# A change to a kernel

A Trainium2 kernel in Tile for eight cores. Each change is traced through the code before it is run; then its result is given, and at the end why.

## The inputs

From the reference program:

~~~python
D_MODEL = 1024
BATCH = 1
SEQ = 256
DEPTH = 2
HEAD_DIM = 64
FOX_HEADS = 8
SB_HEADS = 8
DIFF_HEADS = 4
DIFF_VDIM = 2 * HEAD_DIM
FOX_WIDTH = FOX_HEADS * HEAD_DIM
SB_WIDTH = SB_HEADS * HEAD_DIM
DIFF_QK_WIDTH = DIFF_HEADS * 2 * HEAD_DIM
DIFF_V_WIDTH = DIFF_HEADS * DIFF_VDIM
BRANCH_WIDTH = 512
N_BRANCHES = 3
Q_BLOCK = 128
FFN_DIM = 3584
N_EXPERTS = 8
TOP_K = 2
RMS_EPS = 1e-6
ALIBI_MAX_BIAS = 8.0
N_DENSE = (DEPTH + 1) // 2
N_MOE = DEPTH // 2
SPLIT_SIZES = (FOX_WIDTH, FOX_WIDTH, FOX_WIDTH, FOX_HEADS,
               SB_WIDTH, SB_WIDTH, SB_WIDTH,
               DIFF_QK_WIDTH, DIFF_QK_WIDTH, DIFF_V_WIDTH,
               N_BRANCHES * D_MODEL)
IN_DIM = sum(SPLIT_SIZES)
kernel_name = 'hybrid_fox_stickbreak_diffattn_moe_block'
_drawn_inputs = setup_float32
def setup_float32(seed: int = 0) -> dict:
    key = jax.random.key(0)
    ks = jax.random.split(key, 20)
    f32 = jnp.float32
    def nrm(k, shape, s):
        return jax.random.normal(k, shape, f32) * s
    return {
        'x': nrm(ks[0], (BATCH, SEQ, D_MODEL), 1.0),
        'c': nrm(ks[1], (BATCH, D_MODEL), 1.0),
        'w_ada': nrm(ks[2], (DEPTH, 2, D_MODEL, 3 * D_MODEL), D_MODEL ** -0.5),
        'b_ada': nrm(ks[3], (DEPTH, 2, 3 * D_MODEL), 0.01),
        'norm_g': 1.0 + nrm(ks[4], (DEPTH, 4, D_MODEL), 0.02),
        'w_in': nrm(ks[5], (DEPTH, D_MODEL, IN_DIM), D_MODEL ** -0.5),
        'fox_f_bias': 2.0 + nrm(ks[6], (DEPTH, FOX_HEADS), 0.5),
        'diff_lambda': nrm(ks[7], (DEPTH, 4, HEAD_DIM), 0.1),
        'diff_subln_g': 1.0 + nrm(ks[8], (DEPTH, DIFF_VDIM), 0.02),
        'w_branch': nrm(ks[9], (DEPTH, N_BRANCHES, BRANCH_WIDTH, D_MODEL), BRANCH_WIDTH ** -0.5),
        'w_out': nrm(ks[10], (DEPTH, D_MODEL, D_MODEL), D_MODEL ** -0.5),
        'ffn_w_gate': nrm(ks[11], (N_DENSE, D_MODEL, FFN_DIM), D_MODEL ** -0.5),
        'ffn_w_up': nrm(ks[12], (N_DENSE, D_MODEL, FFN_DIM), D_MODEL ** -0.5),
        'ffn_w_down': nrm(ks[13], (N_DENSE, FFN_DIM, D_MODEL), FFN_DIM ** -0.5),
        'moe_router': nrm(ks[14], (N_MOE, D_MODEL, N_EXPERTS), D_MODEL ** -0.5),
        'moe_w_gate': nrm(ks[15], (N_MOE, N_EXPERTS, D_MODEL, FFN_DIM), D_MODEL ** -0.5),
        'moe_w_up': nrm(ks[16], (N_MOE, N_EXPERTS, D_MODEL, FFN_DIM), D_MODEL ** -0.5),
        'moe_w_down': nrm(ks[17], (N_MOE, N_EXPERTS, FFN_DIM, D_MODEL), FFN_DIM ** -0.5),
    }
def setup_float32(seed=0):
    import zlib
    import numpy as np
    out = dict(_drawn_inputs(seed))
    spreads = {}
    factors = {}
    for name, (base, spread) in spreads.items():
        noise = np.random.default_rng([zlib.crc32(name.encode()), seed]).standard_normal(out[name].shape)
        drawn = base * np.exp(spread * noise) if base else spread * noise
        out[name] = __import__('jax').numpy.asarray(drawn.astype(out[name].dtype))
    for name, factor in factors.items():
        out[name] = (out[name] * factor).astype(out[name].dtype)
    return out
def setup_inputs():
    return {k: jnp.asarray(v).astype(jnp.bfloat16) for k, v in setup_float32(0).items()}
~~~

## The kernel

This version passes the check below. Parts that the changes do not touch are left out, as marked.

~~~python
import math
from concourse import mybir
import concourse.bass as bass
from concourse.masks import make_identity
from concourse.dve_ops import TENSOR_MUL_SAT
BF = mybir.dt.bfloat16
HF = mybir.dt.float16
F32 = mybir.dt.float32
AF = mybir.ActivationFunctionType
OP = mybir.AluOpType
AX = mybir.AxisListType
C8 = ("core_a", "core_b", "hbm")
G = [list(range(8))]
D = 1024
S = 256
# ... lines 16 to 18 left out
I32 = mybir.dt.int32
U32 = mybir.dt.uint32
ET = mybir.EngineType
# ... lines 22 to 34 left out
def kernel(tc, ins, outs):
# ... lines 36 to 41 left out
    def wload(o, i):
# ... lines 43 to 54 left out
        last.append((ins_, cost))
# ... lines 56 to 59 left out
    PE, ACT, DVE = nc.tensor, nc.scalar, nc.vector
    WA, WB, WC = 8, 10, 4
    act = ACT.activation
    def table(f):
        ACT.preload_act_table(f)
    def exp_table():
        ACT.preload_act_table_set("natural_log_exp_and_others")
    with tc.sbuf_pool(name="const", bufs=1) as cp, tc.sbuf_pool(name="wgt", bufs=1) as wp, \
            tc.sbuf_pool(name="act", bufs=1) as ap, tc.sbuf_pool(name="sm", bufs=1) as sp, \
            tc.psum_pool(name="ps", bufs=1) as pp, \
            tc.manual_schedule(engines={ET.PE, ET.Activation, ET.DVE}):
        crow = cp.tile([8, 128], BF, name="crow")
# ... lines 72 to 89 stand in the diff
            wada[l, h] = t
        load_ada(0, 0)
        wload(x_sb[:, 1], ins["x"][0].rearrange("(t p) d -> p t d", p=128)[:, 1])
        nc.sync.dma_start(out=prow[8:72, :], in_=ins["norm_g"].rearrange("l n (k p) -> (l n k) p", p=128))
        nc.sync.dma_start(out=prow[72:84, :], in_=ins["b_ada"].rearrange("l h (t p) -> (l h t) p", p=128))
        nc.sync.dma_start(out=prow[84:86, :], in_=ins["diff_subln_g"][:, :])
        nc.sync.dma_start(out=dlam[:], in_=ins["diff_lambda"].rearrange("l a b -> (l a b)").unsqueeze(0).broadcast_to([128, 512]).rearrange("p (l a b) -> p l a b", l=2, a=4))
        xo = ap.tile([32, D], BF, name="xo", tag="at")
        fb = cp.tile([128, 2], BF, name="fb")
        for l in range(2):
            nc.sync.dma_start(out=fb[:, l:l + 1], in_=ins["fox_f_bias"][l, bass.ds(pid_sp, 1)].unsqueeze(0).broadcast_to([128, 1]))
        identb = cp.tile([128, 128], BF, name="identb")
        make_identity(nc, identb[:])
        ident = cp.tile([128, 128], HF, name="ident")
        make_identity(nc, ident[:])
        def const(name, dt, v, n=128):
            t = cp.tile([128, n], dt, name=name)
            DVE.memset(t[:], v)
            return t
        def sel(t, step, op, fill, base, cm):
            nc.gpsimd.affine_select(out=t[:], in_=t[:], pattern=[[step, t.shape[-1]]], compare_op=op, fill=fill, base=base, channel_multiplier=cm)
        eps = const("eps", F32, 1e-6, 1)
        ones = const("ones", HF, 1.0)
        oneD = const("oneD", BF, 1.0 / D)
        twoD = const("twoD", BF, 2.0 / D)
        cmask = const("cmask", HF, 0.0)
        smask = const("smask", HF, 0.0)
        ntri = const("ntri", F32, -1.0)
# ... lines 118 to 124 stand in the diff
        for i in range(2):
            DVE.memset(sgs[i][:], 0.0)
            DVE.memset(ats[3 + i][:], 0.0)
        sel(big, -1, OP.is_ge, NEG, 128, 1)
        sl = ap.tile([128, 4, 256], F32, name="sl", tag="oe")
        nc.gpsimd.iota(sl[:, 0, :], pattern=[[1, 256]], base=0, channel_multiplier=0, allow_small_or_imprecise_dtypes=True)
        sel(pctri, 1, OP.is_ge, 0.0, 0, -1)
        sel(cmask, -1, OP.is_ge, NEG, 0, 1)
        sel(smask, 1, OP.is_gt, NEG, 0, -1)
        sel(ntri, -1, OP.is_ge, 0.0, 0, 1)
        sel(tris, 1, OP.is_gt, 0.0, 0, -1)
        iota = cp.tile([128, 512], HF, name="iota")
# ... lines 137 to 148 stand in the diff
            hdp = pid_sp // 2
            sl_ = slots[f"mix{l}"]
            o = [0]
            def part(n, k):
                o[0] += n
                return sl_[:, o[0] - n:o[0]].rearrange("p (k f) -> p k f", k=k)
            t2 = part(3072, 8)
            t1 = part(3072, 8)
# ... lines 157 to 159 left out
            to = part(1024, 1)[:, 0, :]
# ... lines 161 to 180 left out
            wload(to, ins["w_out"][l])
            W[l] = (t1, t2, tf, t3, tb, tb2, to)
        def load_ffn(gsrc, usrc, dsrc, nm):
            sl_ = slots.pop(f"ffn{nm}", None) or slot(f"ffn{nm}")
# ... lines 185 to 201 left out
        pc_ = pp.tile([128, 1024], BF, name="ppar", tag="bank5")
        PE.transpose(pc_[:, 0:8], crow[:], identb[0:8, 0:8])
        c_sb = cp.tile([128, 8], F32, name="c_sb")
        DVE.tensor_copy(c_sb[:], pc_[:, 0:8])
        cs = cp.tile([128, 8], F32, name="cs")
        act(cs[:], c_sb[:], AF.Exp, scale=-1.0)
        DVE.tensor_scalar_add(cs[:], cs[:], 1.0)
        DVE.reciprocal(cs[:], cs[:])
        DVE.tensor_tensor(cs[:], cs[:], c_sb[:], op=OP.mult)
        csil = cp.tile([128, 8, 2], BF, name="csil")
        DVE.tensor_copy(csil[:, :, 0], cs[:])
        DVE.tensor_tensor(csil[:, :, 1], cs[:], csil[:, :, 0], op=OP.subtract)
        ppar2 = pp.tile([128, 1024], BF, name="ppar2", tag="bank6")
        PE.transpose(ppar2[:, 0:128], prow[:], identb[:])
        par = cp.tile([128, 128], F32, name="par")
# ... lines 217 to 220 left out
        identf = cp.tile([8, 8], F32, name="identf")
        DVE.tensor_copy(identf[:], ident[0:8, 0:8])
        iotaz = cp.tile([128, 512], BF, name="iotaz")
        DVE.memset(iotaz[:], 0.0)
        def ada_mm(ps, i, l, h):
            w = wada[l, h]
            for t in range(3):
                for k in range(8):
                    PE.matmul(ps[:, 6 * i + 2 * t:6 * i + 2 * t + 2], w[:, k, 128 * t:128 * t + 128], csil[:, k, :], start=(k == 0), stop=(k == 7))
        def exchange(*parts):
            dsts = [p[0] for p in parts]
            with tc.collective(replica_groups=G, shared_outs=dsts, sems=len(parts)) as cc:
                sems = list(cc.sems)
                inc = [cc.remote_dma_broadcast_einops(d, s_, remote_sem=r, **{kind: pat}) for (d, s_, kind, pat), r in zip(parts, sems)]
                for d, r, n in zip(dsts, sems, inc):
                    cc.wait_inc(r, n, acquire=[d])
        def gather(dst, src, pattern):
            exchange((dst, src, "repeat", pattern))
# ... lines 239 to 245 stand in the diff
            act(rs0[:, t:t + 1], ss[:, t:t + 1], AF.Ln, scale=1.0 / D, bias=eps[:])
            act(rs0[:, t:t + 1], rs0[:, t:t + 1], AF.Exp, scale=-0.5)
            DVE.tensor_scalar_mul(xh[:, t, :], x_sb[:, t, :], rs0[:, t:t + 1])
        psa = pp.tile([128, 512], F32, name="ada00", tag="bank7")
        ada_mm(psa, 0, 0, 0)
        ar = cp.tile([128, 3], F32, name="adar00")
        DVE.tensor_reduce(ar[:], psa[:, 0:6].rearrange("p (t a) -> p t a", a=2), axis=AX.X, op=OP.add)
        m0 = cp.tile([128, 3], F32, name="m0")
        DVE.tensor_tensor(m0[:], ar[:], bada[:, 0, :], op=OP.add)
        M0 = cp.tile([128, 24], F32, name="M0")
# ... lines 256 to 258 left out
        pxt = [pp.tile([128, 4, 256], HF, name=f"xt{b}", tag=f"bank{b}") for b in range(3)]
        for t in range(2):
            for k in range(8):
                PE.transpose(pxt[XB[k]][:, k % 4, 128 * t:128 * t + 128], xh[:, t, 128 * k:128 * k + 128], ident[:])
# ... lines 263 to 266 left out
        mb = cp.tile([128, 256], HF, name="mb")
        DVE.tensor_tensor(mb[:], big[:, bass.ds(128 - half * 128, 256)], sl[:].rearrange("p a b -> p (a b)")[:, bass.ds(hd * 256, 256)], op=OP.add)
        def prep(l, h):
            m = mods[l, h]
            A = cp.tile([128, 8], F32, name=f"A{l}{h}")
            DVE.tensor_scalar_add(A[:], m[:, 8:16], 1.0)
            DVE.tensor_tensor(A[:], A[:], gall[:, l, 2 * h, :], op=OP.mult)
            GG = cp.tile([128, 8], F32, name=f"GG{l}{h}")
            DVE.tensor_tensor(GG[:], m[:, 16:24], gall[:, l, 2 * h + 1, :], op=OP.mult)
            return A, m[:, 0:8], GG
        mp = {(0, 0): prep(0, 0)}
        nlam = cp.tile([128, 2], F32, name="nlam")
        hT = ap.tile([128, 8, S], HF, name="hT0", tag="hev", bufs=2)
        A, B, _ = mp[0, 0]
        for k in range(8):
            src = pxt[XB[k]][:, k % 4, :]
            if XB[k] != 1:
                DVE.tensor_scalar(hT[:, k, :], src, A[:, k:k + 1], B[:, k:k + 1], op0=OP.mult, op1=OP.add)
            else:
                act(hT[:, k, :], src, AF.Identity, scale=A[:, k:k + 1], bias=B[:, k:k + 1])
        nfb = cp.tile([128, 2], F32, name="nfb")
        DVE.tensor_scalar_mul(nfb[:], fb[:], -1.0)
        for l in range(2):
            lam_init = 0.8 - 0.6 * math.exp(-0.3 * l)
            pr = sp.tile([128, 2, 64], F32, name="pr")
            dv = dlam[:, l].rearrange("p (a b) f -> p a b f", b=2)
            DVE.tensor_tensor(pr[:], dv[:, :, 0, :], dv[:, :, 1, :], op=OP.mult)
            s2 = sp.tile([128, 2], F32, name="s2")
            DVE.tensor_reduce(s2[:], pr[:], axis=AX.X, op=OP.add)
# ... lines 296 to 298 left out
        xT = cp.tile([128, 8, 32], F32, name="xT")
        sxx = cp.tile([128, 32], F32, name="sxx")
        msm = cp.tile([128, 3, 3], F32, name="msm")
        M3 = cp.tile([128, 3, 24], F32, name="M3")
        rout32 = cp.tile([128, 8, 8], F32, name="rout32")
        rB = cp.tile([8, 1], F32, name="rB")
        def small_setup():
            pt = pp.tile([128, 1024], BF, name="xot", tag="bank6")
            for k in range(8):
                PE.transpose(pt[:, 32 * k:32 * k + 32], xo[:, 128 * k:128 * k + 128], identb[0:32, 0:32])
            DVE.tensor_copy(xT[:].rearrange("p k t -> p (k t)"), pt[:, 0:256])
# ... lines 310 to 316 stand in the diff
                PE.matmul(st[:, 0:32], oneD[:], sq[:, k, :], start=(k == 0), stop=(k == 7))
            DVE.tensor_copy(sxx[:], st[:, 0:32])
        def later_mods():
            ps = pp.tile([128, 512], F32, name="adas", tag="bank7")
            for i, (l, h) in enumerate([(0, 1), (1, 0), (1, 1)]):
                ada_mm(ps, i, l, h)
            r = cp.tile([128, 9], F32, name="adarr")
            DVE.tensor_reduce(r[:], ps[:, 0:18].rearrange("p (t a) -> p t a", a=2), axis=AX.X, op=OP.add)
            DVE.tensor_tensor(msm[:].rearrange("p a t -> p (a t)"), r[:], bada[:, 1:4, :].rearrange("p a t -> p (a t)"), op=OP.add)
            MM = cp.tile([128, 8, 9], F32, name="MM")
# ... lines 327 to 330 left out
                mods[a] = M3[:, i, :]
            mp[0, 1] = prep(0, 1)
        def bk(v):
            return v.unsqueeze(2).broadcast_to([128, 8, 32])
        def bt(v):
            return v.unsqueeze(1).broadcast_to([128, 8, 32])
        def rsqrt_ms(o, i):
            act(o, i, AF.Ln, bias=eps[:])
# ... lines 339 to 345 stand in the diff
            st = pp.tile([128, 512], F32, name="st", tag="bank7")
            for k in range(8):
# ... lines 348 to 356 stand in the diff
                    PE.matmul(st2[:, 32:64], oneD[:], sgg[:, k, :], start=(k == 0), stop=(k == 7))
                for k in range(8):
                    PE.matmul(st2[:, 64:96], twoD[:], xy[:, k, :], start=(k == 0), stop=(k == 7))
            if nxt is None:
                rsqrt_ms(r[:], st[:, 0:32])
                DVE.tensor_tensor(yg[:], yg[:], bt(r[:]), op=OP.mult)
                DVE.tensor_tensor(xT[:], xT[:], yg[:], op=OP.add)
                return
# ... lines 365 to 368 left out
            if early:
                A, B, _ = mp[nxt]
                DVE.tensor_tensor(xa[:], xT[:], bk(A[:]), op=OP.mult)
                DVE.tensor_tensor(ya_[:], yg[:], bk(A[:]), op=OP.mult)
            q = sp.tile([128, 32], F32, name="qs")
            DVE.tensor_tensor(q[:], st2[:, 32:64], r[:], op=OP.mult)
            DVE.tensor_tensor(q[:], q[:], st2[:, 64:96], op=OP.add)
            DVE.tensor_tensor(q[:], q[:], r[:], op=OP.mult)
            DVE.tensor_tensor(q[:], q[:], sxx[:], op=OP.add)
            r2 = sp.tile([128, 32], F32, name="rstd2")
            rsqrt_ms(r2[:], q[:])
            if early:
                DVE.tensor_tensor(ya_[:], ya_[:], bt(r[:]), op=OP.mult)
                DVE.tensor_tensor(xa[:], xa[:], ya_[:], op=OP.add)
            else:
                DVE.tensor_tensor(yg[:], yg[:], bt(r[:]), op=OP.mult)
                DVE.tensor_tensor(xT[:], xT[:], yg[:], op=OP.add)
                later_prep(MM)
                A, B, _ = mp[nxt]
                DVE.tensor_tensor(xa[:], xT[:], bk(A[:]), op=OP.mult)
            lga = None
            if nxt == (1, 1):
                pl = pp.tile([128, 512], F32, name="pl", tag="bank6")
                for k in range(8):
# ... lines 393 to 404 stand in the diff
                lga = sp.tile([8, 8, 32], F32, name="lga")
                parts.insert(0, (lga[:], lgo[:], "repeat", "R p t -> S p R t"))
            exchange(*parts)
            if early:
                DVE.tensor_tensor(yg[:], yg[:], bt(r[:]), op=OP.mult)
                DVE.tensor_tensor(xT[:], xT[:], yg[:], op=OP.add)
            else:
                mp[1, 0] = prep(1, 0)
                mp[1, 1] = prep(1, 1)
                prb = pp.tile([128, 512], F32, name="prb", tag="bank6")
                for k in range(8):
                    PE.matmul(prb[0:8, 0:1], rout32[:, k, :], M3[:, 2, k:k + 1], start=(k == 0), stop=(k == 7))
# ... lines 417 to 419 left out
            warm(warms[1])
            own_squares()
            warm(warms[0])
            return ev, lga
        def reduce_y(yacc, between=None, warms=0):
            yb = ap.tile([128, 8, 8, 32], HF, name="yb")
            for i in range(4):
                eng = DVE.tensor_copy if i % 2 == 0 else ACT.copy
                eng(yb[:].rearrange("p s k t -> p k s t")[:, 2 * i:2 * i + 2], yacc[i][:].rearrange("p (k s t) -> p k s t", k=2, t=32))
            yr = ap.tile([128, 8, 256], HF, name="yr")
            parts = [(yr[:], yb[:].rearrange("p s k t -> p s (k t)"), "rearrange", "R p S f -> S p R f")]
            res = None
            if between is not None:
                res, part = between()
                parts.append(part)
# ... lines 435 to 437 left out
            warm(warms)
            py = pp.tile([128, 512], F32, name="pyr", tag="bank6")
            for r in range(8):
                PE.matmul(py[:, 0:256], ident[:], yr[:, r, :], start=(r == 0), stop=(r == 7))
            return py[:, 0:256], res
        def accs():
            return [pp.tile([128, 512], F32, name=f"yacc{i}", tag=f"bank{2 + i}") for i in range(4)]
        def mixer(l, hT):
            t1, t2, tf, t3, tb, tb2, to = W[l]
            lam_init = 0.8 - 0.6 * math.exp(-0.3 * l)
            def bank(b, name, dt=F32):
                return pp.tile([128, 512 if dt == F32 else 1024], dt, name=name, tag=f"bank{b}")
            def acc(o, lhs, rhs):
                for k in range(8):
                    PE.matmul(o, lhs(k), rhs(k), start=(k == 0), stop=(k == 7))
            def mm(o, a, b, start=False, stop=False):
                PE.matmul(o, a, b, start=start, stop=stop, skip_group_check=True)
            def hk(k):
                return hT[:, k, :]
            pf = bank(7, "pf")
            for t in range(2):
                acc(pf[:, t:t + 1], lambda k: hT[:, k, 128 * t:128 * t + 128], lambda k: tf[:, k, :])
            pd = bank(2, "pd")
# ... lines 461 to 463 left out
            DVE.tensor_scalar(f1[:], pf[:, 0:2], -1.0, nfb[:, l:l + 1], op0=OP.mult, op1=OP.add)
# ... lines 465 to 469 left out
            DVE.scalar_tensor_tensor(sf[:], f1[:], 0.0, f2[:], op0=OP.max, op1=OP.add)
# ... lines 471 to 473 left out
            nsf = sp.tile([128, 4, 128], HF, name="nsf")
            DVE.tensor_copy(nsf[:], sfh[:].rearrange("p a t -> p (a t)").unsqueeze(2).broadcast_to([128, 4, 128]))
            dq = sp.tile([128, 128], HF, name="dq")
            DVE.tensor_scalar_mul(dq[:], pd[:, bass.ds(half * 128, 128)], 0.125)
            dk = sp.tile([128, 256], HF, name="dk")
            ACT.copy(dk[:], pd[:, 256:512])
            pq = bank(0, "pq")
            acc(pq[:, 0:256], lambda k: t1[:, k, 0:128], hk)
            qT = sp.tile([128, 256], HF, name="qT")
            DVE.tensor_scalar_mul(qT[:], pq[:, 0:256], 0.125)
            pD = [bank(5 + j, f"pD{j}") for j in range(2)]
            for j in range(2):
                mm(pD[j][:, 0:256], dq[64 * j:64 * j + 64, :], dk[64 * j:64 * j + 64, :], start=True)
            for j in range(2):
                mm(pD[j][:, 0:256], ident[:], mb[:], stop=True)
# ... lines 489 to 492 left out
            for j in range(2):
                DVE.tensor_reduce(mx[:, 2 + j:3 + j], pD[j][:, 0:256], axis=AX.X, op=OP.max, negate=True)
            acc(pq[:, 256:512], lambda k: t1[:, k, 128:256], hk)
            kT = sp.tile([128, 256], HF, name="kT")
            for j in range(2):
                act(pde[:, j, :], pD[j][:, 0:256], AF.Exp, bias=mx[:, 2 + j:3 + j], accum_out=sm[:, 2 + j:3 + j])
            DVE.tensor_copy(kT[:], pq[:, 256:512])
            pv = bank(1, "pv")
            acc(pv[:, 0:128], lambda k: hT[:, k, 0:128], lambda k: t2[:, k, 256:384])
            DVE.reciprocal(rc[:, 2:4], sm[:, 2:4])
            DVE.tensor_tensor(rc[:, 3:4], rc[:, 3:4], nlam[:, l:l + 1], op=OP.mult)
            dgd = sp.tile([128, 2, 128], HF, name="dgd")
            for j in range(2):
                DVE.tensor_scalar_mul(dgd[:, j, :], ident[:], rc[:, 2 + j:3 + j])
            pz = bank(4, "pz")
            mm(pz[:, 0:256], kT[64:128, 0:128], qT[64:128, 0:256], start=True)
            mm(pz[:, 256:384], kT[64:128, 128:256], qT[64:128, 128:256])
            pS = bank(3, "pS")
            mm(pS[:, 0:128], qT[0:64, 0:128], kT[0:64, 0:128], start=True)
            mm(pS[:, 128:384], qT[0:64, 128:256], kT[0:64, 0:256])
            mm(pz[:, 0:128], ident[:], smask[:])
            mm(pz[:, 256:384], ident[:], smask[:])
            mm(pS[:, 0:128], ident[:], cmask[:])
            mm(pS[:, 256:384], ident[:], cmask[:])
            for a in range(2):
                mm(pS[:, 0:128], nsf[:, 2 * a, :], pctri[:])
                mm(pS[:, 128:256], nsf[:, 2 * a, :], pctri[:])
                mm(pS[:, 256:384], nsf[:, 2 * a, :], ones[:])
                mm(pS[:, 256:384], nsf[:, 2 * a + 1, :], pctri[:], stop=(a == 1))
            az = sp.tile([128, 384], F32, name="az")
            act(az[:], pz[:, 0:384], AF.Abs)
            act(az[:], az[:], AF.Exp, scale=-1.0)
            act(az[:], az[:], AF.Ln, bias=1.0)
            acc(pv[:, 128:256], lambda k: hT[:, k, 128:256], lambda k: t2[:, k, 256:384])
            DVE.tensor_reduce(mx[:, 0:1], pS[:, 0:128], axis=AX.X, op=OP.max, negate=True)
            DVE.tensor_reduce(mx[:, 1:2], pS[:, 128:384], axis=AX.X, op=OP.max, negate=True)
            pvs = bank(7, "pvs")
            acc(pvs[:, 0:128], lambda k: hT[:, k, 0:128], lambda k: t1[:, k, 256:384])
            pTd = bank(2, "pTd")
# ... lines 532 to 534 left out
            vd = sp.tile([128, 2, 128], HF, name="vd")
            DVE.tensor_copy(vd[:].rearrange("p a b -> p (a b)"), pv[:, 0:256])
            eTd = sp.tile([128, 256], HF, name="eTd")
            DVE.tensor_copy(eTd[:], pTd[:, 0:256])
            acc(pvs[:, 128:256], lambda k: hT[:, k, 128:256], lambda k: t1[:, k, 256:384])
            spz = sp.tile([128, 384], F32, name="spz")
            DVE.scalar_tensor_tensor(spz[:], pz[:, 0:384], 0.0, az[:], op0=OP.max, op1=OP.add)
# ... lines 542 to 544 left out
            pod = bank(5, "pod")
            for c in range(2):
                mm(pod[:, 0:128], eTd[:, 128 * c:128 * c + 128], vd[:, c, :], start=(c == 0), stop=(c == 1))
            mm(pz[:, 0:256], ntri[:], spz[:, 0:256])
            mm(pz[:, 128:256], none[:], spz[:, 256:384])
            mm(pz[:, 256:384], ntri[:], spz[:, 256:384], stop=True)
            vs = sp.tile([128, 2, 128], HF, name="vs")
            ACT.copy(vs[:].rearrange("p a b -> p (a b)"), pvs[:, 0:256])
            DVE.reciprocal(rc[:, 0:2], sm[:, 0:2])
            dgf = sp.tile([128, 2, 128], HF, name="dgf")
            for j in range(2):
                DVE.tensor_scalar_mul(dgf[:, j, :], ident[:], rc[:, j:j + 1])
# ... lines 557 to 559 left out
            pTf = bank(3, "pTf")
# ... lines 561 to 572 left out
            po = bank(6, "po")
            mm(po[0:64, 0:256], vs[:, 0, 0:64], eT[:, 0:256], start=True)
            mm(po[0:64, 128:256], vs[:, 1, 0:64], eT[:, 256:384], stop=True)
            pot = bank(1, "pot", HF)
            PE.transpose(pot[:, 0:128], odn[:], ident[:])
            mm(po[64:128, 0:256], vs[:, 0, 64:128], ae[:, 0:256], start=True)
            mm(po[64:128, 128:256], vs[:, 1, 64:128], ae[:, 256:384], stop=True)
            od = sp.tile([128, 128], HF, name="od")
            DVE.tensor_scalar(od[:], pot[:, 0:128], subgf[:, l:l + 1], 1.0 - lam_init, op0=OP.mult, op1=OP.mult)
# ... lines 582 to 587 left out
            pgA = bank(0, "pgA")
            pgB = bank(7, "pgB")
            gm = ap.tile([128, 1536], F32, name="gm", tag="gm")
            gs = gm[:, 0:768]
            mg = gm[:, 768:1536].rearrange("p (a b) -> p a b", a=3)
# ... lines 593 to 597 left out
            pb2 = bank(1, "pb2")
            for h4 in range(4):
                PE.matmul(pb2[:, 0:256], tb2[:, h4, :], oed[:, 2 * h4:2 * h4 + 2, :], start=(h4 == 0), stop=(h4 == 3))
            DVE.tensor_tensor(mg[:, 2, :], pb2[:, 0:256], gs[:, 512:768], op=OP.mult)
            pb0 = bank(4, "pb0")
            pb1 = bank(2, "pb1")
            for r in range(8):
                PE.matmul(pb0[:, 0:256], tb[0:64, r, :], oe[0:64, r, :], start=(r == 0), stop=(r == 7))
                PE.matmul(pb1[:, 0:256], tb[64:128, r, :], oe[64:128, r, :], start=(r == 0), stop=(r == 7))
# ... lines 607 to 613 stand in the diff
                PE.matmul(ya[j // 2][:, 256 * (j % 2):256 * (j % 2) + 256], to[:, 128 * j:128 * j + 128], mb_[:], start=True, stop=True)
            return ya
        ffnw = load_ffn(ins["ffn_w_gate"][0], ins["ffn_w_up"][0], ins["ffn_w_down"][0], "f")
        ya = mixer(0, hT)
        load_mixer(1)
        moew = [load_ffn(ins["moe_w_gate"][0, e], ins["moe_w_up"][0, e], ins["moe_w_down"][0, e], f"m{e}") for e in range(8)]
        py, MM = reduce_y(ya, later_mods, warms=2)
        hh, _ = chain(py, 0, 0, (0, 1), MM, warms=(3, WB))
        table(AF.Silu)
        ya = accs()
        at = ap.tile([128, 4, S], HF, name="at", tag="at")
        wt, wd = ffnw
        def fdown(f):
            p0 = 64 if f == 3 else 0
            for j in range(8):
                PE.matmul(ya[j // 2][:, 256 * (j % 2):256 * (j % 2) + 256], wd[p0:128, f, 128 * j:128 * j + 128], at[p0:128, f, :],
                          start=(f == 0 and j % 2 == 0), stop=(f == 3), skip_group_check=True)
        for f in range(4):
            pg = pp.tile([128, 512], F32, name="pgu", tag=f"bank{f % 2}")
# ... lines 633 to 639 stand in the diff
                fdown(f - 1)
        fdown(3)
        exp_table()
        py, _ = reduce_y(ya, warms=WA)
        hT, _ = chain(py, 0, 1, (1, 0), warms=(3, WB))
        ya = mixer(1, hT)
        py, _ = reduce_y(ya, warms=WA)
        hh, lga = chain(py, 1, 0, (1, 1), warms=(3, WB))
        def clear(e):
            nc.gpsimd.memset(moew[e][1][0:64, 3, :], 0.0)
        gu = [pp.tile([128, 512], F32, name=f"gu{i}", tag=f"bank{i}") for i in range(2)]
        ya = accs()
        for i in range(2):
# ... lines 653 to 669 stand in the diff
        mi = sp.tile([128, 2, 8], U32, name="mi")
        for t in range(2):
            DVE.max(m8[:, t, :], lg[:, t, :])
            DVE.max_index(mi[:, t, :], m8[:, t, :], lg[:, t, :])
        z2 = sp.tile([128, 2], F32, name="z2")
        DVE.tensor_tensor(z2[:], m8[:, :, 1], m8[:, :, 0], op=OP.subtract)
        act(z2[:], z2[:], AF.Exp)
        table(AF.Silu)
        mf = sp.tile([128, 2, 2], F32, name="mf")
        DVE.tensor_copy(mf[:], mi[:, :, 0:2])
        iob = iota8[:].unsqueeze(1).broadcast_to([128, 2, 8])
        isk = [sp.tile([128, 2, 8], HF, name=f"is{a}") for a in range(2)]
        for a in range(2):
# ... lines 683 to 695 stand in the diff
        poss = sp.tile([128, 24], F32, name="poss")
        DVE.scalar_tensor_tensor(slot1[:].rearrange("p a b -> p (a b)"), pos[:, 0:16], 1.0, mk2, op0=OP.add, op1=OP.mult)
        why = "at most 256 tokens choose an expert"
# ... lines 699 to 709 stand in the diff
            c = cnt[ET.PE][e]
            PE.move_shape([PE.shape_register(e)], [[(1, c)]])
            c = cnt[ET.Activation][e]
            ACT.move_shape([ACT.shape_register(e), ACT.shape_register(8 + e)], [[(1, c)], [(1, c), (256, 2)]])
            c = cnt[ET.DVE][e]
            DVE.move_shape([DVE.shape_register(e), DVE.shape_register(8 + e)], [[(1, c), (256, 2)], [(1, c)]])
        def dmm(e, o, w, r, **k):
            g = PE.shape_register(e)
            PE.matmul(o.shape_from_register(g), w, r.shape_from_register(g), skip_group_check=True, **k)
        hTg = {}
# ... lines 720 to 732 stand in the diff
                if q == 0:
                    g = DVE.shape_register(e)
                    DVE.tensor_copy(o.shape_from_register(g), i_.shape_from_register(g))
                else:
                    g = ACT.shape_register(8 + e)
                    act(o.shape_from_register(g), i_.shape_from_register(g), AF.Copy)
# ... lines 739 to 775 stand in the diff
            for t in range(2):
                for s_ in range(4):
                    PE.transpose(pcs[:, 256 * s_ + 128 * t:256 * s_ + 128 * t + 128], pcx[0][:, t, 0, 128 * s_:128 * s_ + 128], ident[:])
            ACT.copy(Cmb[:].rearrange("p a b -> p (a b)"), pcs[:])
        yT = [ap.tile([128, 4, 768], HF, name=f"yT{i}", tag=["oe", "gm"][i]) for i in range(2)]
        def gateup(e, f):
            i = (4 * e + f) % 2
            for j in range(2):
                for k in range(8):
                    dmm(e, gu[i][:, 256 * j:256 * j + 256], moew[e][0][:, k, j, FT[f]:FT[f] + 128], hTg[e][:, k, :], start=(k == 0), stop=(k == 7))
# ... lines 786 to 792 left out
        def down(e, f):
            r = ats[3 + e % 2] if f == 3 else ats[f]
            for j in range(8):
                dmm(e, ya[j // 2][:, 256 * (j % 2):256 * (j % 2) + 256], moew[e][1][:, f, 128 * j:128 * j + 128], r[:],
                    start=(f == 0 and j % 2 == 0), stop=(f == 3))
            if f == 3:
                for q in range(4):
                    o = yT[q // 2][:, 2 * (q % 2):2 * (q % 2) + 2, bass.ds(off[e], 256)]
                    (DVE.tensor_copy if q < 2 else nc.scalar.copy)(o, ya[q][:].rearrange("p (a b) -> p a b", a=2))
        def slots_to_rows(s_):
            pt = pp.tile([128, 1024], HF, name="yst", tag=f"bank{[6, 7, 0, 1][s_]}")
# ... lines 804 to 819 stand in the diff
                combine_cols(i // 4 - 2)
            if i == 15:
# ... lines 822 to 838 stand in the diff
            to_tokens(s_)
# ... lines 840 to 852 stand in the diff
        ov = out[0].rearrange("(r t) (q f) -> q t r f", t=32, q=4)
        for q in range(4):
            (nc.sync if q % 2 == 0 else nc.scalar).dma_start(out=ov[q], in_=oall[32 * q:32 * q + 32])
~~~

## The check

Each version is built for the chip and then run in the instruction-level simulator with its race detector on. The run must end, and the outputs must be finite and agree with the reference within bounds. A version can fail by a data race, a semaphore race, a deadlock, NaN or inf, wrong values, a read of memory that it has not written, or a refusal by the build. The simulator fills memory that was never written with NaN and refuses most reads of bytes that still belong to an earlier tile. Tile gives a tile its slot at its first write; tiles of one tag take their slots in the order in which the code first writes them, while other ready work may be reordered; a deadlock over slots is found when the kernel is built.

## Change 1, to the kernel above

~~~diff
--- before.py
+++ after.py
@@ -72,18 +72,20 @@
         nc.sync.dma_start(out=crow[:], in_=ins["c"].rearrange("o (k p) -> (o k) p", p=128))
         prow = cp.tile([128, 128], BF, name="prow")
         DVE.memset(prow[:], 0.0)
-        dlam = cp.tile([128, 2, 4, 64], BF, name="dlam")
+        dlam = sp.tile([128, 2, 4, 64], BF, name="dlam", tag="nsf")
         rout = cp.tile([128, 8, 8], BF, name="rout")
         exp_table()
         x_sb = ap.tile([128, 2, D], BF, name="x_sb", tag="yr")
         wload(x_sb[:, 0], ins["x"][0].rearrange("(t p) d -> p t d", p=128)[:, 0])
         def slot(nm):
-            return wp.tile([128, 12288], BF, name=nm, tag="big", bufs=5)
+            return wp.tile([128, 11784], BF, name=nm, tag="big", bufs=6)
         wada = {}
-        slots = {n: slot(n) for n in ("adas", "mix0", "ffnf", "mix1", "ffnm0")}
+        slots = {n: slot(n) for n in ("adas", "mix0", "ffnf", "mix1", "ffnm0", "ffnm1")}
         adas = slots["adas"]
+        wada00 = ap.tile([128, 3072], BF, name="wada00", tag="gm")
         def load_ada(l, h):
-            t = adas[:, 3072 * (2 * l + h):3072 * (2 * l + h) + 3072].rearrange("p (k f) -> p k f", k=8)
+            i = 2 * l + h - 1
+            t = (adas[:, 3072 * i:3072 * i + 3072] if i >= 0 else wada00[:]).rearrange("p (k f) -> p k f", k=8)
             src = ins["w_ada"][l, h].rearrange("(k p) f -> p k f", p=128)
             for q in range(4):
                 wload(t[:, 2 * q:2 * q + 2], src[:, 2 * q:2 * q + 2])
@@ -118,7 +120,7 @@
         none = const("none", F32, -1.0)
         pctri = const("pctri", HF, 1.0)
         tris = const("tris", HF, 1.0)
-        big = ap.tile([128, 384], F32, name="big", tag="gm")
+        big = ap.tile([128, 384], F32, name="big", tag="az")
         DVE.memset(big[:], 0.0)
         sgs = [ap.tile([128, 256], BF, name=f"sgs{i}") for i in range(2)]
         ats = [ap.tile([128, 256], BF, name=f"ats{i}") for i in range(5)]
@@ -137,12 +139,13 @@
         nc.gpsimd.iota(iota[:], pattern=[[1, 512]], base=1, channel_multiplier=0, allow_small_or_imprecise_dtypes=True)
         iota8 = cp.tile([128, 8], F32, name="iota8")
         nc.gpsimd.iota(iota8[:], pattern=[[1, 8]], base=0, channel_multiplier=0, allow_small_or_imprecise_dtypes=True)
-        def warm(n, w=512):
+        def warm(n, w=512, bank=0):
             if n:
-                t = pp.tile([128, 512], F32, name="warm", tag="bank0")
+                t = pp.tile([128, 512], F32, name="warm", tag=f"bank{bank}")
                 for _ in range(n):
                     PE.matmul(t[:, 0:w], ident[:], iotaz[:, 0:w], start=True, stop=True)
-        nc.gpsimd.memset(slots["ffnm0"][0:64, 7168 + 3072:7168 + 4096], 0.0)
+        for n in ("ffnm0", "ffnm1"):
+            nc.gpsimd.memset(slots[n][0:64, 7168 + 3072:7168 + 4096], 0.0)
         W = {}
         def load_mixer(l):
             wi = ins["w_in"][l].rearrange("(k p) f -> p k f", p=128)
@@ -239,7 +242,7 @@
         mods = {}
         ss = cp.tile([128, 2], F32, name="ss")
         rs0 = cp.tile([128, 2], F32, name="rs0")
-        junk = ap.tile([128, D], F32, name="junk", tag="P")
+        junk = ap.tile([128, D], F32, name="junk", tag="hev", bufs=2)
         xh = ap.tile([128, 2, D], HF, name="xh", tag="yb")
         for t in range(2):
             act(junk[:], x_sb[:, t, :], AF.Square, accum_out=ss[:, t:t + 1])
@@ -310,7 +313,7 @@
             own_squares()
             DVE.tensor_copy(rout32[:], rout[:])
         def own_squares():
-            sq = sp.tile([128, 8, 32], BF, name="sqx")
+            sq = sp.tile([128, 8, 32], BF, name="sqx", tag="vd")
             act(sq[:], xT[:], AF.Square)
             st = pp.tile([128, 512], F32, name="stx", tag="bank7")
             for k in range(8):
@@ -339,7 +342,7 @@
             act(o, o, AF.Exp, scale=-0.5)
         def chain(yps, l, h, nxt, MM=None, warms=(0, 0)):
             y3 = yps.rearrange("p (k t) -> p k t", t=32)
-            sqy = sp.tile([128, 8, 32], BF, name="sqy")
+            sqy = sp.tile([128, 8, 32], BF, name="sqy", tag="kT")
             act(sqy[:], y3, AF.Square)
             yg = sp.tile([128, 8, 32], F32, name="yg")
             DVE.tensor_tensor(yg[:], y3, bk(mp[l, h][2][:]), op=OP.mult)
@@ -348,9 +351,9 @@
                 PE.matmul(st[:, 0:32], oneD[:], sqy[:, k, :], start=(k == 0), stop=(k == 7))
             r = sp.tile([128, 32], F32, name="rstd")
             if nxt is not None:
-                xy = sp.tile([128, 8, 32], BF, name="xy")
+                xy = sp.tile([128, 8, 32], BF, name="xy", tag="dk")
                 DVE.tensor_tensor(xy[:], xT[:], yg[:], op=OP.mult)
-                sgg = sp.tile([128, 8, 32], BF, name="sgg")
+                sgg = sp.tile([128, 8, 32], BF, name="sgg", tag="qT")
                 act(sgg[:], yg[:], AF.Square)
                 st2 = pp.tile([128, 512], F32, name="st2", tag="bank1")
                 for k in range(8):
@@ -393,12 +396,12 @@
                     PE.matmul(pl[0:8, 0:32], rout32[:, k, :], xa[:, k, :], start=(k == 0), stop=(k == 7))
             hx = sp.tile([128, 8, 32], F32, name="hx", tag="yga")
             DVE.tensor_tensor(hx[:], xa[:], bt(r2[:]), op=OP.mult)
+            hm = sp.tile([128, 8, 32], HF, name="hm", tag="vs")
+            DVE.tensor_tensor(hm[:], hx[:], bk(B), op=OP.add)
             if nxt == (1, 1):
                 lgo = sp.tile([8, 32], F32, name="lgo")
                 DVE.tensor_tensor(lgo[:], pl[0:8, 0:32], r2[0:8, :], op=OP.mult)
                 DVE.tensor_scalar_add(lgo[:], lgo[:], rB[:])
-            hm = sp.tile([128, 8, 32], HF, name="hm")
-            DVE.tensor_tensor(hm[:], hx[:], bk(B), op=OP.add)
             ev = ap.tile([128, 8, S], HF, name="hev", tag="hev", bufs=2)
             parts = [(ev[:].rearrange("p k (r t) -> p k r t", t=32), hm[:], "repeat", "R p k t -> S p k R t")]
             if nxt == (1, 1):
@@ -607,7 +610,7 @@
             DVE.tensor_tensor(mg[:, 0, :], pb0[:, 0:256], gs[:, 0:256], op=OP.mult)
             DVE.tensor_tensor(mg[:, 0, :], mg[:, 0, :], mg[:, 2, :], op=OP.add)
             DVE.tensor_tensor(mg[:, 1, :], pb1[:, 0:256], gs[:, 256:512], op=OP.mult)
-            mb_ = sp.tile([128, 256], HF, name="mgb")
+            mb_ = sp.tile([128, 256], HF, name="mgb", tag="eTd")
             DVE.tensor_tensor(mb_[:], mg[:, 0, :], mg[:, 1, :], op=OP.add)
             ya = accs()
             for j in range(8):
@@ -633,7 +636,7 @@
             for j in range(2):
                 for k in range(8):
                     PE.matmul(pg[:, 256 * j:256 * j + 256], wt[:, k, j, FT[f]:FT[f] + 128], hh[:, k, :], start=(k == 0), stop=(k == 7))
-            sg = sp.tile([128, 256], F32, name="sg", bufs=2)
+            sg = sp.tile([128, 256], F32, name="sg", tag=["az", "spz"][f % 2])
             act(sg[:], pg[:, 0:256], AF.Silu)
             DVE.tensor_tensor(at[:, f, :], sg[:], pg[:, 256:512], op=OP.mult)
             if f > 0:
@@ -653,17 +656,14 @@
             DVE.memset(gu[i][:], 0.0)
         for q in range(4):
             ACT.copy(ya[q][:], iotaz[:])
+        warm(4, bank=6)
         prt = pp.tile([128, 512], F32, name="prt", tag="bank7")
         lgf = lga[:].rearrange("p r t -> p (r t)")
         for t in range(2):
             PE.transpose(prt[:, 8 * t:8 * t + 8], lgf[:, 128 * t:128 * t + 128], identf[:])
         hTok = ap.tile([128, 2, D], HF, name="hTok", tag="yr")
         ptk = [pp.tile([128, 1024], HF, name="ptk", tag=f"bank{6 + t}") for t in range(2)]
-        for t in range(2):
-            for k in range(8):
-                PE.transpose(ptk[t][:, 128 * k:128 * k + 128], hh[:, k, 128 * t:128 * t + 128], ident[:])
-        for t, q in ((0, 0), (0, 1), (1, 0)):
-            ACT.copy(hTok[:, t, 512 * q:512 * q + 512], ptk[t][:, 512 * q:512 * q + 512])
+        warm(4, bank=6)
         lg = sp.tile([128, 2, 8], F32, name="lg")
         DVE.tensor_copy(lg[:].rearrange("p a b -> p (a b)"), prt[:, 0:16])
         m8 = sp.tile([128, 2, 8], F32, name="m8")
@@ -683,13 +683,17 @@
             DVE.tensor_tensor(isk[a][:], iob, mf[:, :, a:a + 1].broadcast_to([128, 2, 8]), op=OP.is_equal)
         mk = sp.tile([128, 2, 8], HF, name="mk")
         DVE.tensor_tensor(mk[:], isk[0][:], isk[1][:], op=OP.add)
-        DVE.tensor_copy(hTok[:, 1, 512:1024], ptk[1][:, 512:1024])
         pos = gu[1]
         mk2 = mk[:].rearrange("p a b -> p (a b)")
         PE.matmul(pos[:, 16:24], ones[:], mk[:, 0, :], start=True, stop=False, skip_group_check=True)
         PE.matmul(pos[:, 16:24], ones[:], mk[:, 1, :], start=False, stop=False, skip_group_check=True)
         PE.matmul(pos[:, 0:16], tris[:], mk2, start=False, stop=False, skip_group_check=True)
         PE.matmul(pos[:, 8:16], ones[:], mk[:, 0, :], start=False, stop=True, skip_group_check=True)
+        for t in range(2):
+            for k in range(8):
+                PE.transpose(ptk[t][:, 128 * k:128 * k + 128], hh[:, k, 128 * t:128 * t + 128], ident[:])
+        ACT.copy(hTok[:, 0, 0:512], ptk[0][:, 0:512])
+        ACT.copy(hTok[:, 0, 512:1024], ptk[0][:, 512:1024])
         ci = sp.tile([1, 8], I32, name="ci")
         DVE.tensor_scalar_max(ci[:], pos[0:1, 16:24], 1.0)
         slot1 = sp.tile([128, 2, 8], F32, name="slot1")
@@ -699,11 +703,14 @@
         cnt = {}
         for eng in (ET.PE, ET.Activation):
             _, cnt[eng] = nc.values_load_multi_w_load_instructions(ci[0:1, :], engines=[eng], min_val=1, max_val=256, skip_runtime_bounds_check_because=why)
-        P = ap.tile([128, 8, 2, 256], BF, name="P", tag="P")
+        P = {}
         def onehot(e):
+            P[e] = ap.tile([128, 2, 256], BF, name="P", tag="P", bufs=2)
             for t in range(2):
-                DVE.tensor_scalar(P[:, e, t, :], iota[:, 0:256], slot1[:, t, e:e + 1], None, op0=OP.is_equal)
+                DVE.tensor_scalar(P[e][:, t, :], iota[:, 0:256], slot1[:, t, e:e + 1], None, op0=OP.is_equal)
         onehot(0)
+        DVE.tensor_copy(hTok[:, 1, 0:512], ptk[1][:, 0:512])
+        DVE.tensor_copy(hTok[:, 1, 512:1024], ptk[1][:, 512:1024])
         DVE.tensor_copy(poss[:], pos[:, 0:24])
         _, cnt[ET.DVE] = nc.values_load_multi_w_load_instructions(ci[0:1, :], engines=[ET.DVE], min_val=1, max_val=256, skip_runtime_bounds_check_because=why)
         def shapes(e):
@@ -720,13 +727,13 @@
         def gather_e(e, h_):
             if h_ == 0:
                 shapes(e)
-                hTg[e] = ap.tile([128, 8, 256], BF, name="hTg", tag="hTg", bufs=2)
+                hTg[e] = ap.tile([128, 8, 256], BF, name="hTg", tag="hev", bufs=2)
             for q in range(2):
                 gp = pp.tile([128, 512], F32, name="gp", tag=f"bank{6 + q}")
                 k0 = 4 * h_ + 2 * q
                 for c in range(2):
                     for t in range(2):
-                        dmm(e, gp[:, 256 * c:256 * c + 256], hTok[:, t, 128 * (k0 + c):128 * (k0 + c) + 128], P[:, e, t, :],
+                        dmm(e, gp[:, 256 * c:256 * c + 256], hTok[:, t, 128 * (k0 + c):128 * (k0 + c) + 128], P[e][:, t, :],
                             start=(c == 0 and t == 0), stop=(t == 1))
                 o = hTg[e][:, k0:k0 + 2, :]
                 i_ = gp[:].rearrange("p (a b) -> p a b", a=2)
@@ -739,37 +746,42 @@
         gather_e(0, 0)
         gather_e(0, 1)
         onehot(1)
-        w12 = sp.tile([128, 2, 2], F32, name="w12")
-        wd_ = sp.tile([128, 2], F32, name="wden")
-        DVE.tensor_scalar_add(wd_[:], z2[:], 1.0)
-        DVE.reciprocal(w12[:, 0, :], wd_[:])
-        DVE.tensor_tensor(w12[:, 1, :], w12[:, 0, :], z2[:], op=OP.mult)
-        ca = sp.tile([128, 16], F32, name="ca")
-        cb = sp.tile([128, 16], F32, name="cbb")
-        DVE.memset(ca[:, 0:8], 0.0)
-        DVE.memset(cb[:, 0:8], 0.0)
-        DVE.tensor_copy(ca[:, 8:16], poss[:, 16:24])
-        DVE.tensor_tensor(cb[:, 8:16], ca[:, 8:16], ca[:, 7:15], op=OP.add)
-        DVE.tensor_tensor(ca[:, 8:16], cb[:, 8:16], cb[:, 6:14], op=OP.add)
-        DVE.tensor_tensor(cb[:, 8:16], ca[:, 8:16], ca[:, 4:12], op=OP.add)
-        oi = sp.tile([1, 8], I32, name="oi")
-        DVE.tensor_scalar_min(oi[:], cb[0:1, 7:15], 512.0)
-        _, off = nc.values_load_multi_w_load_instructions(oi[0:1, :], engines=[ET.Activation, ET.DVE], min_val=0, max_val=512, skip_runtime_bounds_check_because="clamped to 512 above")
-        pse = sp.tile([128, 2, 8], F32, name="pse")
-        DVE.scalar_tensor_tensor(pse[:], poss[:, 0:16].rearrange("p (a b) -> p a b", a=2), 1.0, cb[:, 7:15].unsqueeze(1).broadcast_to([128, 2, 8]), op0=OP.add, op1=OP.add)
-        ps12 = sp.tile([128, 2, 2], F32, name="ps12")
-        for a in range(2):
-            pm = sp.tile([128, 2, 8], F32, name="pm")
-            DVE.tensor_tensor(pm[:], pse[:], isk[a][:], op=OP.mult)
-            DVE.tensor_reduce(ps12[:, a, :], pm[:], axis=AX.X, op=OP.add)
-        Cmb = ap.tile([128, 4, 256], HF, name="Cmb", tag="hev", bufs=2)
+        off = []
+        def packing():
+            w12 = sp.tile([128, 2, 2], F32, name="w12")
+            wd_ = sp.tile([128, 2], F32, name="wden")
+            DVE.tensor_scalar_add(wd_[:], z2[:], 1.0)
+            DVE.reciprocal(w12[:, 0, :], wd_[:])
+            DVE.tensor_tensor(w12[:, 1, :], w12[:, 0, :], z2[:], op=OP.mult)
+            ca = sp.tile([128, 16], F32, name="ca")
+            cb = sp.tile([128, 16], F32, name="cbb")
+            DVE.memset(ca[:, 0:8], 0.0)
+            DVE.memset(cb[:, 0:8], 0.0)
+            DVE.tensor_copy(ca[:, 8:16], poss[:, 16:24])
+            DVE.tensor_tensor(cb[:, 8:16], ca[:, 8:16], ca[:, 7:15], op=OP.add)
+            DVE.tensor_tensor(ca[:, 8:16], cb[:, 8:16], cb[:, 6:14], op=OP.add)
+            DVE.tensor_tensor(cb[:, 8:16], ca[:, 8:16], ca[:, 4:12], op=OP.add)
+            oi = sp.tile([1, 8], I32, name="oi")
+            DVE.tensor_scalar_min(oi[:], cb[0:1, 7:15], 512.0)
+            _, o_ = nc.values_load_multi_w_load_instructions(oi[0:1, :], engines=[ET.Activation, ET.DVE], min_val=0, max_val=512, skip_runtime_bounds_check_because="clamped to 512 above")
+            pse = sp.tile([128, 2, 8], F32, name="pse")
+            DVE.scalar_tensor_tensor(pse[:], poss[:, 0:16].rearrange("p (a b) -> p a b", a=2), 1.0, cb[:, 7:15].unsqueeze(1).broadcast_to([128, 2, 8]), op0=OP.add, op1=OP.add)
+            ps12 = sp.tile([128, 2, 2], F32, name="ps12")
+            for a in range(2):
+                pm = sp.tile([128, 2, 8], F32, name="pm")
+                DVE.tensor_tensor(pm[:], pse[:], isk[a][:], op=OP.mult)
+                DVE.tensor_reduce(ps12[:, a, :], pm[:], axis=AX.X, op=OP.add)
+            off.extend(o_)
+            ps.extend([ps12, w12])
+        ps = []
+        Cmb = ap.tile([128, 4, 256], HF, name="Cmb", tag="at")
         pcx = []
         def combine_cols(t):
             if t == 0:
                 pcx.append(ap.tile([128, 2, 2, 512], HF, name="pc", tag="yb"))
             pc = pcx[0][:, t]
             for a in range(2):
-                DVE.tensor_scalar(pc[:, a, :], iota[:], ps12[:, a, t:t + 1], w12[:, a, t:t + 1], op0=OP.is_equal, op1=OP.mult)
+                DVE.tensor_scalar(pc[:, a, :], iota[:], ps[0][:, a, t:t + 1], ps[1][:, a, t:t + 1], op0=OP.is_equal, op1=OP.mult)
             DVE.tensor_tensor(pc[:, 0, :], pc[:, 0, :], pc[:, 1, :], op=OP.add)
         def combine_rows():
             pcs = pp.tile([128, 1024], HF, name="pcs", tag="bank6")
@@ -804,16 +816,18 @@
             for j in range(8):
                 PE.transpose(pt[:, 128 * j:128 * j + 128], yT[j // 4][:, j % 4, 128 * s_:128 * s_ + 128], ident[:])
             for q in range(2):
-                (DVE.tensor_copy if q == 0 else ACT.copy)(yS[:, s_, 512 * q:512 * q + 512], pt[:, 512 * q:512 * q + 512])
+                (DVE.tensor_copy if q == 0 else ACT.copy)(yS[s_ // 2][:, s_ % 2, 512 * q:512 * q + 512], pt[:, 512 * q:512 * q + 512])
         def to_tokens(s_):
             for j in range(8):
-                PE.matmul(ya[j // 2][:, 256 * (j % 2):256 * (j % 2) + 256], yS[:, s_, 128 * j:128 * j + 128], Cmb[:, s_, :],
+                PE.matmul(ya[j // 2][:, 256 * (j % 2):256 * (j % 2) + 256], yS[s_ // 2][:, s_ % 2, 128 * j:128 * j + 128], Cmb[:, s_, :],
                           start=(s_ == 0 and j % 2 == 0), stop=(s_ == 3), skip_group_check=True)
         for i in range(32):
             e, f = divmod(i, 4)
             if f == 0 and 1 <= e <= 6:
                 onehot(e + 1)
             gateup(e, f)
+            if i == 1:
+                packing()
             if e < 7 and f in (1, 2):
                 gather_e(e + 1, f - 1)
             if i in (9, 13):
@@ -822,17 +836,16 @@
                 combine_rows()
             if f == 3 and e + 2 < 8:
                 clear(e + 2)
-            if i == 0:
-                clear(1)
             if i >= 2:
                 down(*divmod(i - 2, 4))
             if i == 29:
-                yS = ap.tile([128, 4, D], HF, name="yS", tag="P")
+                yS = [ap.tile([128, 2, D], HF, name="yS0", tag="yb")]
                 slots_to_rows(0)
                 slots_to_rows(1)
         down(7, 2)
         down(7, 3)
         ya = accs()
+        yS.append(ap.tile([128, 2, D], HF, name="yS1", tag="hev", bufs=2))
         for s_ in (2, 3):
             slots_to_rows(s_)
         for s_ in range(4):
@@ -840,13 +853,13 @@
         exp_table()
         py, _ = reduce_y(ya, warms=WA)
         chain(py, 1, 1, None)
-        xb = sp.tile([128, 8, 32], BF, name="xb")
+        xb = sp.tile([128, 8, 32], BF, name="xb", tag="dk")
         DVE.tensor_copy(xb[:], xT[:])
         po = pp.tile([128, 1024], BF, name="pout", tag="bank0")
         for k in range(8):
             q = k // 2
             PE.transpose(po[32 * q:32 * q + 32, 128 * (k % 2):128 * (k % 2) + 128], xb[:, k, :], identb[:], tile_position=(0, 32 * q))
-        ob = sp.tile([128, 256], BF, name="ob")
+        ob = sp.tile([128, 256], BF, name="ob", tag="vd")
         DVE.tensor_copy(ob[:], po[:, 0:256])
         oall = ap.tile([128, 8, 256], BF, name="oall", tag="hev", bufs=2)
         gather(oall[:], ob[:], "R p f -> S p R f")
~~~

### Trace

1. Hunks in order.
- `dlam` goes to sp tag `nsf`. Weight slots become 11784 wide, `bufs=6`, with `ffnm1` added. `wada00` takes ap tag `gm`; `load_ada` is reindexed.
- `big` moves to ap tag `az`.
- `warm` gains `bank`. An early memset covers `ffnm0` and `ffnm1`.
- `junk` goes to `hev`.
- `sqx`, `sqy`, `xy`, `sgg`, `hm`, `mgb`, `sg`, `xb` and `ob` move to mixer tags. `hm` is computed before `lgo`.
- Router: two `warm(4, bank=6)` calls; `ptk` transposes after the `pos` matmuls; `hTok` copies re-split.
- `P` becomes one tile per expert, two buffers. `hTg` uses `hev`.
- `packing()` is deferred to i == 1. `Cmb` uses `at`.
- `yS` splits into `yb` and `hev`. `clear(1)` is removed.

2. Does each user fit 11784 elements? Experts place down weights at 7168: 7168 + 4·1024 = 11264. `adas` holds three pieces: 9216. For the mixer, `t1` and `t2` are 3072 each, `to` is 1024. The uses of `tb` and `tb2` show 8·128 = 1024 and 4·128 = 512, and `tf` is 8·1. A gate part of 8·384 = 3072 brings the sum to exactly 11784. The `t3` line is left out, but its three gates of 128 columns from 3·1024/8 give that size.

3. Reindexing: (0,1), (1,0), (1,1) give i = 0, 1, 2, ending at 9216. (0,0) has i = -1 and takes `wada00[:]`, 6144 bytes, equal to `gm` at 1536·4. `ada_mm(psa, 0, 0, 0)` reads it before mixer 0 first writes `gm`. `big` no longer shares that tag, and ap's `az` has no other printed user; the mixer's `az` is in sp.

4. Total space per partition. Weights: 6·23568 − 5·24576 = +18528. `big`: +1536. `P`: 8192 to 2048, −6144. The `hTg` tag: −8192. `dlam`: −1024. Eight 512-byte sp tiles: −4096. `sg`: −2048. Net −1440 bytes. Rounding a weight slot to 32 bytes adds 16 each, 96 in all. The total shrinks.

5. Could the weight slots stall? Six tiles fill six slots: adas, mix0, ffnf, mix1, m0, m1. m2 to m5 follow release of the first four, each used before the expert loop. m6 needs m0, last read by `down(0, 3)` at i=5, and `clear(6)` comes at i=19. m7 needs m1, last read at i=9, with `clear(7)` at i=23. No holder waits for a later tile.

6. Who zeroes expert 1's padding once `clear(1)` is gone? `down(1, 3)` reads `moew[1][1][:, 3, :]` on all 128 partitions. The new memset covers `[0:64, 10240:11264]` of `slots["ffnm1"]`, and `load_ffn(..., "m1")` pops that same tile. `clear(e + 2)` at e=0 starts at expert 2. Every expert is covered: 0 and 1 early, 2 to 7 in the loop.

7. sp tags. `dlam` is 2·4·64·2 = 1024 bytes, the size of `nsf`; its printed reads, in the lambda loop, precede mixer 0. `sqy`/`kT`, `xy`/`dk`, `sgg`/`qT` and `hm`/`vs` are 512 bytes each and are written in `chain`, after the mixer's readers. `mgb` follows the `pod` matmuls that read `eTd`. `sg` alternates `az` and `spz` in the dense FFN; its f=2 write waits only for the DVE read of f=0. `xb` and `ob` come after the last chain.

8. Could `small_setup`, whose call is left out, request `sqx` while `vd` is live, and lock? `vd` is written after `pvs` starts in bank 7 and last read by the `pod` matmuls, before `ACT.copy(vs...)` reads `pvs`. `own_squares` itself needs bank 7 for `stx`. A call inside that window would already lock bank 7 in the passing version, so the call lies outside it, and outside `vd`'s life.

9. `hm` before `lgo`: both are DVE work on finished `hx`, `r2` and `pl`. `B` is bound earlier, and the exchange follows both. Its `vs` slot is free, since the `po` matmuls precede `chain`.

10. `hev`, two slots: junk, hT0, ev(0,0), ev(0,1), ev(1,0)=`hh`, hTg[0..7], yS1, oall. hTg[0] takes the slot of the mixer 1 input, already finished. hTg[1], written at i=1, needs `hh` released; its last readers are the `ptk` transposes, earlier on PE. hTg[2] at i=5 needs hTg[0], whose last reader `gateup(0, 3)` is at i=3. hTg[7] at i=25 needs hTg[5], done at i=23. yS1 needs hTg[6], done at i=27; oall needs hTg[7]. Remote writes into `ev` and `oall` go through `shared_outs` with `acquire`, so the slot's dependency is declared. All are 4096 bytes, `junk` as 1024·4 included.

11. Router banks. Both `ptk` tiles are declared before the second `warm`, which also uses bank 6. Does the declaration hold the bank? The first write decides: warm, warm, then ptk[0] after `pos`. The warm tiles have no reader. Bank 7: prt, read by the `lg` copy, then ptk[1]. PE waits for `mk`, which DVE derives from `prt` without needing `ptk`, so there is no cycle. ACT fills `hTok[:, 0]` in two halves and DVE `hTok[:, 1]` in two halves, all before `gather_e(0, 0)`. ACT and DVE read different banks, clear of the PSUM collision rule in the Trainium skill's "PSUM — Partial Sum Buffer".

12. `P`: P[0] and P[1] precede the loop; P[1] is read at i=1 and 2. P[2], at i=4, reuses P[0]'s slot after both gathers of expert 0. P[3] at i=8 follows P[1]. P[7] at i=24 is read at i=25 and 26. `P[e][:, t, :]` keeps the 256-element unit-step row.

13. `packing()` at i=1 fills `off` and `ps`. First use of `off` is `down(0, 3)` at i=5; first use of `ps` is `combine_cols(0)` at i=9. `poss` was copied before `gateup(0, 1)` reuses `gu[1]`. `z2` and `isk` have no later writer. ACT's load of `oi` waits on DVE work that depends on no later ACT work.

14. `yb`: `pc` at i=9 and 13 is read by `combine_rows` at i=15. yS0 at i=29 follows. The final `yb` follows `to_tokens`. Indices s=0,1 reach yS[0] and s=2,3 reach yS[1], appended beforehand. `Cmb` in `at` is 2048 bytes, after the dense FFN's `at`, and written whole by ACT before reading.

15. No fault was found. The riskiest new access is the reuse of `hev` by `hTg`; it closes through `gateup` reading hTg[e] two experts before that slot is rewritten, and through the `ptk` transposes finishing with `hh`. What remains uncertain lies in left-out lines. The forecast is a pass.

Verdict before the run: it passes the check (chance of passing: 88 in 100).

### Result

The version passed the check.

## Why change 1 passed

A near version deadlocked:

~~~text
concourse.bass_interp.DeadlockException: Deadlock detected!
Tile ffnm6_765 (needed by I-2626, InstMemset from kernel.py::652) is waiting for a slot of tag 'big' of pool 'wgt' (bufs=6); all of that tag's slots are held by ffnm0_128, ffnm1_129, ffnm2_713, ffnm3_726, ffnm4_739, ffnm5_752.
Tile warm_1661 (needed by I-1662, InstMatmult from kernel.py::146) is waiting for a slot of tag 'bank0' of pool 'ps' (bufs=1); all of that tag's slots are held by gu0_1649.
If the tiles on a line above must be live at the same time, raise bufs= for their tag or give some of them another tag.
[cut]
~~~

From that version to this one:

~~~diff
--- before.py
+++ after.py
@@ -140,7 +140,7 @@
         iota8 = cp.tile([128, 8], F32, name="iota8")
         nc.gpsimd.iota(iota8[:], pattern=[[1, 8]], base=0, channel_multiplier=0, allow_small_or_imprecise_dtypes=True)
-        def warm(n, w=512):
+        def warm(n, w=512, bank=0):
             if n:
-                t = pp.tile([128, 512], F32, name="warm", tag="bank0")
+                t = pp.tile([128, 512], F32, name="warm", tag=f"bank{bank}")
                 for _ in range(n):
                     PE.matmul(t[:, 0:w], ident[:], iotaz[:, 0:w], start=True, stop=True)
@@ -657,5 +657,5 @@
         for q in range(4):
             ACT.copy(ya[q][:], iotaz[:])
-        warm(4)
+        warm(4, bank=6)
         prt = pp.tile([128, 512], F32, name="prt", tag="bank7")
         lgf = lga[:].rearrange("p r t -> p (r t)")
@@ -664,5 +664,5 @@
         hTok = ap.tile([128, 2, D], HF, name="hTok", tag="yr")
         ptk = [pp.tile([128, 1024], HF, name="ptk", tag=f"bank{6 + t}") for t in range(2)]
-        warm(4)
+        warm(4, bank=6)
         lg = sp.tile([128, 2, 8], F32, name="lg")
         DVE.tensor_copy(lg[:].rearrange("p a b -> p (a b)"), prt[:, 0:16])
~~~

The place most easily broken is the router's warm-up. `DVE.memset(gu[i][:], 0.0)` is the first write of `gu[0]`, so it takes the only `bank0` slot before the added warm-ups. The `gateup` matmuls write `gu[0]` until trip 30, so it cannot be released before then.

The near version's `warm(4)` used `tag="bank0"`. Its message says `warm_1661` waits for `bank0`, held by `gu0_1649`. PE is listed in `tc.manual_schedule`, so the `gateup` matmuls stay behind the warm matmul that waits for them. The line on `ffnm6_765` is likely a consequence: its slot needs `ffnm0` released by `down(0, 3)`, also later on PE. Which of the two warm calls is `warm_1661` the message does not name; likely the first.

Here `warm(4, bank=6)` reaches `tag=f"bank{bank}"`. Earlier `bank6` tiles, such as `pl` and `prb`, are read before the expert phase; the reader of `prb` is in left-out lines. The warm tiles have no reader, so `ptk[0]` can follow. The deciding rule, from the code's `bufs=1` and the message, is that a new tile of a tag waits for the holder's release. The starting kernel has no warm call at this place; its other calls come when `gu[0]` is not held.

On a chip. No chip run of this version is shown, and a pass in the simulator leaves that open.

The trace in hindsight. Step 11 decided it: both warm tiles are followed through bank 6. It never says why the default bank 0 would fail, nor who held bank 6 before.

Step 15 is false: "two experts before that slot is rewritten". `gateup(0, 3)` is trip 3 and hTg[2] is written at trip 5: two trips, within expert 1, as step 10 has it. Step 7's "waits only for the DVE read of f=0" is false: `act(sg[:], pg[:, 0:256], AF.Silu)` also waits for the gate matmuls.

Recounted, 11784, −1440 and the trip numbers hold. Step 2 took `t3`, and step 8 the call of `small_setup`, from left-out lines. Step 8's "would already lock bank 7" does not follow for a call after the second `acc(pvs[:, 128:256], ...)`: in the printed lines the ACT copy of `pvs` into `vs` then needs no later PE work, so bank 7 could still be released, and only the run shows that the call makes no lock. The pass settles space and slot cycles in this build.

To carry over. When warm-up matmuls are added to a manually scheduled PE queue, check that the bank they name is not held by a tile whose remaining uses come later on that queue.
